# A change to a kernel

A Trainium2 kernel in raw Bass. Each change is traced through the code before it is run; then its result is given, and at the end why.

## The inputs

From the reference program:

~~~python
D_MODEL = 1024
BATCH = 1
SEQ = 256
DEPTH = 2
N_MIXERS = 4
ALPHA = (2 * DEPTH) ** 0.25
BETA = (8 * DEPTH) ** -0.25
LN_EPS = 1e-5
ML_HEADS = 4
ML_DV = D_MODEL // ML_HEADS
ML_DK = ML_DV // 2
ML_CHUNK = 64
ML_IN = 2 * ML_HEADS * ML_DK + 2 * D_MODEL + 4 * ML_HEADS
GLA_HEADS = 4
GLA_DK = D_MODEL // 2 // GLA_HEADS
GLA_DV = D_MODEL // GLA_HEADS
GLA_RANK = 16
GLA_TAU = 16.0
GLA_CHUNK = 32
GLA_IN = 2 * GLA_HEADS * GLA_DK + 2 * D_MODEL + 2 * GLA_RANK
LRU_WIDTH = D_MODEL
LRU_BLOCKS = 4
LRU_BW = LRU_WIDTH // LRU_BLOCKS
CONV_WIDTH = 4
LRU_C = 8.0
LRU_IN = 2 * LRU_WIDTH
MLA_HEADS = 8
MLA_NOPE = 128
MLA_ROPE = 64
MLA_DV = 128
MLA_Q_RANK = 384
MLA_KV_RANK = 256
MLA_IN = MLA_Q_RANK + MLA_KV_RANK + MLA_ROPE
ROPE_THETA = 10000.0
Q_BLOCK = 128
N_EXPERTS = 16
EXPERT_FF = 1024
CAPACITY_FACTOR = 2
N_MLSTM = (DEPTH - 0 + N_MIXERS - 1) // N_MIXERS
N_GLA = (DEPTH - 1 + N_MIXERS - 1) // N_MIXERS
N_LRU = (DEPTH - 2 + N_MIXERS - 1) // N_MIXERS
DEPTH_2 = 1
def setup_inputs(seed=0):
    out = dict(first_inputs(seed))
    for name, value in second_inputs(seed + 1).items():
        if name != "x":
            out[name + "_2"] = value
    return out
def setup_inputs(seed=0):
    import zlib
    import numpy as np
    out = dict(_drawn_inputs(seed))
    spreads = {}
    factors = {'mlstm_norm_g': 8.0,
     'gla_gate_b': 5.401,
     'gla_norm_g': 8.0,
     'attn_norm_2': 7.44,
     'ffn_norm_2': 3.907,
     'conv_b_2': 3.917,
     'final_norm_2': 2.865}
    for name, (base, spread) in spreads.items():
        noise = np.random.default_rng([zlib.crc32(name.encode()), seed]).standard_normal(out[name].shape)
        drawn = base * np.exp(spread * noise) if base else spread * noise
        out[name] = __import__('jax').numpy.asarray(drawn.astype(out[name].dtype))
    for name, factor in factors.items():
        out[name] = (out[name] * factor).astype(out[name].dtype)
    return out
~~~

## The kernel

This version passes the check below. Parts that the changes do not touch are left out, as marked.

~~~python
import math
from contextlib import ExitStack
import numpy as np
import concourse.bass as bass
from concourse import mybir
ALU = mybir.AluOpType
ACT = mybir.ActivationFunctionType
AX = mybir.AxisListType
F32 = mybir.dt.float32
U8 = mybir.dt.uint8
P = 128
S = 256
TT = S // P
D = 1024
KC = D // P
DEPTH = 2
ALPHA = (2 * DEPTH) ** 0.25
LN_EPS = 1e-5
RMS_EPS = 1e-6
BIG = 1e30
H = 4
DK = 128
DV = 256
VW = DV + 1
GLA_TAU = 16.0
RANK = 16
E = 16
CAP = 2 * S // E
EG = P // CAP
NG = E // EG
AH = 16
AD = 64
BUCKETS = 32
MAXDIST = 128
FF = 2816
FB = FF // P
UPT = FF // S
SLOTS = 8
TILE = 4096
TPE = 6
T_MLSTM = 0
T_MOE = [8, 112]
T_GLA = 104
T_QKV = 208
T_WO = 214
T_UP = 216
T_DOWN = T_UP + UPT
N_DOWN = (FB + 3) // 4
LEVELS = [64, 32, 16, 8, 4, 2, 1]
WROW = 3 * P
ROOM = 9600
ROOM_SLOTS = 2
ROOM_FREE = [T_MLSTM + 5, T_GLA + 5]
def ring_plan():
    slots, before = [], []
    last = {s: None for s in range(SLOTS)}
    for n in range(T_DOWN + N_DOWN):
        layer = next((i for i, base in enumerate(T_MOE) if base <= n < base + E * TPE), None)
        def freed(s):
            if s < SLOTS:
                return -1 if last[s] is None else last[s]
            had = last.get((layer, s))
            return ROOM_FREE[layer] + 0.5 if had is None else had
        s = min(range(SLOTS if layer is None else SLOTS + ROOM_SLOTS), key=freed)
        key = s if s < SLOTS else (layer, s)
        slots.append(s)
        before.append(last.get(key))
        last[key] = n
    return slots, before
SLOT_OF, TILE_BEFORE = ring_plan()
def constants():
# ... lines 72 to 74 left out
    after = np.where(i[:, None] > i[None, :], BIG, 0).astype(np.float32)
    before = np.where(i[:, None] < i[None, :], BIG, 0).astype(np.float32)
    slots = np.tile(np.arange(1, CAP + 1, dtype=np.float32), (P, 1))
    n = np.arange(DEPTH * E)
    logit_of = (i[:, None] % (DEPTH * E) == n[None, :]).astype(np.float32)
    main = np.concatenate([ident, flip, after, before, slots, logit_of], 1)
    masks = np.zeros((P, len(LEVELS), P), np.float32)
    for lv, L in enumerate(LEVELS):
        masks[:, lv] = (i[:, None] // L) == (i[None, :] // L ^ 1)
# ... lines 84 to 89 left out
    onehot = (np.arange(BUCKETS)[:, None] == bucket[None, :]).astype(np.float32)
    return main, masks.reshape(P, -1), onehot
def build(nc, t, out):
    with ExitStack() as ctx:
        build_in(nc, t, out, ctx)
def build_in(nc, t, out, ctx):
    def sem(name):
        return ctx.enter_context(nc.semaphore(name))
    def sbuf(name, cols, dt=F32):
        return ctx.enter_context(nc.sbuf_tensor(name, [P, cols], dt))
    ring = sbuf("weight_ring", SLOTS * TILE)
    consts = sbuf("consts", 4 * P + CAP + DEPTH * E)
    ident = consts[:, 0:P]
# ... lines 103 to 109 left out
    router_t = sbuf("router", DEPTH * KC * E)
    level_masks = sbuf("level_masks", 2 * len(LEVELS) * 64, U8)
    x_tok_t = sbuf("x_tok", TT * D)
    xT_t = sbuf("xT", KC * S)
# ... lines 114 to 124 left out
    def rooms(*sizes):
        at, got = 0, []
        for n in sizes:
            got.append(room[:, at:at + n])
            at += n
        assert at <= ROOM, at
        return got
    stats = small[:, 0:48].rearrange("p (n s) -> p n s", s=6)
    meanvar = small[:, 48:64].rearrange("p (n s) -> p n s", s=2)
# ... lines 134 to 164 left out
    gate_b_cols = small[:, 80:88]
    A = gb_t[:, :].rearrange("p (s h t) -> p s h t", s=TT, h=H)
    selg_t, aff_t, affT_t, work_t, picked_t, part_t, _ = rooms(S, 32, 256, 256, 256, S, 96)
    x_perm = acc_t[:, :].rearrange("p (t k n) -> p t k n", t=TT, k=KC)
    xin_t, exp_t = x_tok_t[:, 0:1024], x_tok_t[:, 1024:2048]
    sel_t, turned_t = xT_t[:, 0:1024], xT_t[:, 1024:1024 + 2 * S]
    hid, silu_g = xT_t[:, 1536:1536 + S], xT_t[:, 1792:1792 + S]
    xinT = xin_t.rearrange("p (k n) -> p k n", k=KC)
    sel = sel_t.rearrange("p (t n) -> p t n", t=TT)
    selg = selg_t.rearrange("p (t n) -> p t n", t=TT)
    hid_blocks = hid.rearrange("p (n k) -> p k n", k=KC)
    hidT = turned_t[:, 0:S].rearrange("p (k n) -> p k n", k=KC)
    selT = turned_t[:, S:2 * S]
    w_router = router_t[:, :].rearrange("p (k l n) -> p k l n", l=DEPTH, k=KC)
    aff = aff_t.rearrange("p (t e) -> p t e", t=TT)
    top8 = small[0:E, 160:192]
    row_max_r = small[:, 136:138]
    row_sum_r = small[:, 138:140]
    inv_sum_r = small[:, 140:142]
    aqk_t, av_t, prob_t, probT_t = rooms(16 * S, TT * D, 1536, 768)
    aqk = aqk_t.rearrange("p (n s) -> p n s", s=S)
    av = av_t.rearrange("p (t d) -> p t d", t=TT)
    probs = prob_t.rearrange("p (b n) -> p b n", b=4)
    probsT = probT_t.rearrange("p (b n) -> p b n", b=2)
    bias_flip = acc_t[:, :].rearrange("p (b h n) -> p b h n", b=2, h=4)
    neg_max = small[:, 192:200]
    prob_sum = small[:, 200:208]
    inv_prob = small[:, 208:216]
    rel_T = room[0:BUCKETS, 8900:8916]
    dist_hot = room[0:BUCKETS, 8400:8400 + S]
    bias_rows = room[0:AH, 8960:8960 + WROW]
    ffh_t, conv_t, convw_t, _ = rooms(FB * S, 2 * 1024, 4 * 2 * FB, 984)
    convrow_t = room[:, 8864:8864 + 4 * P]
    ffh = ffh_t.rearrange("p (n s) -> p n s", s=S)
    conv = conv_t.rearrange("p (b n s) -> p b n s", b=2, s=S)
    conv_cols = convw_t.rearrange("p (j n) -> p j n", j=4)
    conv_rows = convrow_t[0:2 * FB, :].rearrange("p (j n) -> p j n", j=4)
    square_sum = small[:, 156:158]
    half_squares = small[:, 244:248]
    PS = [ctx.enter_context(nc.psum_tensor(f"bank{i}", [P, 512], F32)) for i in range(8)]
    bias_dram = nc.dram_tensor("bias_rows_dram", (AH, WROW), F32, kind="Internal")
    landed = [sem(f"landed{i}") for i in range(SLOTS + ROOM_SLOTS)]
    tile_used = sem("tile_used")
    ident_landed = sem("ident_landed")
    const_landed = sem("const_landed")
    x_landed = [sem(f"x_landed{i}") for i in range(TT)]
    first_half_landed = sem("first_half_landed")
    small_landed = [sem(f"small_landed{i}") for i in range(6)]
    rows_landed = sem("rows_landed")
    gain_landed = sem("gain_landed")
    router_landed = sem("router_landed")
    ones_ready = sem("ones_ready")
    masks_ready = sem("masks_ready")
    tokens_ready = sem("tokens_ready")
    tr_done = sem("tr_done")
    tr_act, tr_dve = sem("tr_act"), sem("tr_dve")
    proj_act, proj_dve = sem("proj_act"), sem("proj_dve")
    piece_done = sem("piece_done")
    piece_out = sem("piece_out")
    gate_ready = sem("gate_ready")
    out_rows = sem("out_rows")
    var_ready = sem("var_ready")
    root_done = sem("root_done")
    x_sum = sem("x_sum")
    dve_seq, act_seq = sem("dve_seq"), sem("act_seq")
    zeros_ready = sem("zeros_ready")
    gates_zero = sem("gates_zero")
    gates_done = sem("gates_done")
    gates_biased = sem("gates_biased")
    gates_split = sem("gates_split")
    gate_soft = sem("gate_soft")
    gate_rows = sem("gate_rows")
    gate_columns = sem("gate_columns")
    gate_scalars = sem("gate_scalars")
    mb_done, scores_done = sem("mb_done"), sem("scores_done")
    spread_done = sem("spread_done")
    decay_done = sem("decay_done")
    weights_done = sem("weights_done")
    num_done = sem("num_done")
    head_out = sem("head_out")
    glr_done, glr_copied = sem("glr_done"), sem("glr_copied")
    glr_zero = sem("glr_zero")
    z_done, z_ready, z_soft = sem("z_done"), sem("z_ready"), sem("z_soft")
    b_ready = sem("b_ready")
    diffs_done = sem("diffs_done")
    decays_exp = sem("decays_exp")
    scaled_done = sem("scaled_done")
    prod_done = sem("prod_done")
    placed = sem("placed")
    diag_done, diag_placed = sem("diag_done"), sem("diag_placed")
    gla_out = sem("gla_out")
    logits_part, logits_copied = sem("logits_part"), sem("logits_copied")
    logits_done = sem("logits_done")
    router_max, aff_exp, aff_ready = (
        sem("router_max"), sem("aff_exp"), sem("aff_ready"))
    affT_done = sem("affT_done")
    slots_ready, slotsT_done = sem("slots_ready"), sem("slotsT_done")
    sel_ready = sem("sel_ready")
    alpha_x = sem("alpha_x")
    xin_done, xin_act, xin_dve = (
        sem("xin_done"), sem("xin_act"), sem("xin_dve"))
    selg_ready = sem("selg_ready")
    turned_copied = sem("turned_copied")
    exp_act, exp_dve = sem("exp_act"), sem("exp_dve")
    silu_done = sem("silu_done")
    hid_written, hid_done = sem("hid_written"), sem("hid_done")
    turned = sem("turned")
    comb_done = sem("comb_done")
    perm_ready, half_out, half_sum = sem("perm_ready"), sem("half_out"), sem("half_sum")
    relb_done, relb_copied, relb_stored = sem("relb_done"), sem("relb_copied"), sem("relb_stored")
    bias_landed = [sem("bias_landed0"), sem("bias_landed1")]
    s_done, max_done, probs_exp, p_ready = sem("s_done"), sem("max_done"), sem("probs_exp"), sem("p_ready")
    pt_done, pt_copied, o_done, o_copied = sem("pt_done"), sem("pt_copied"), sem("o_done"), sem("o_copied")
    convT_done, convT_copied = sem("convT_done"), sem("convT_copied")
    taps_done, conv_done, ff_silu, ff_ready = sem("taps_done"), sem("conv_done"), sem("ff_silu"), sem("ff_ready")
    last_half = sem("last_half")
    final_sum, final_square, final_total = sem("final_sum"), sem("final_square"), sem("final_total")
    final_root, final_rows = sem("final_root"), sem("final_rows")
    out_landed = sem("out_landed")
    def slot(n):
        s = SLOT_OF[n]
        if s < SLOTS:
            return ring[:, s * TILE:(s + 1) * TILE]
        at = ROOM - (SLOTS + ROOM_SLOTS - s) * TILE
        return room[:, at:at + TILE]
    def landings(n):
        twice = range(T_UP, T_DOWN)
        return 16 * sum(2 if m in twice else 1 for m in range(n + 1) if SLOT_OF[m] == SLOT_OF[n])
    def arrived(pe, n):
        pe.wait_ge(landed[SLOT_OF[n]], landings(n))
    class Chain:
        def __init__(self, eng, s):
            self.eng, self.s, self.n = eng, s, 0
        def link(self, ins):
            self.n += 1
            ins.then_inc(self.s, 1)
            self.eng.wait_ge(self.s, self.n)
    N_LEVELS = len(LEVELS) + 1
    def moved(ap, offset, *dims):
        return bass.AP(ap.tensor, ap.offset + offset, [ap.ap[0], *dims])
    U_X0, U_Y0, U_M0, U_X1, U_Y1, U_M1, U_ATT, U_FFN, U_OUT = range(9)
    def tokens_count(use, tt):
        if use == U_ATT:
            return TT * (use - 1) + 2 * (tt + 1)
        return TT * (use - 1 + (use >= U_ATT)) + tt + 1
    def taken(stage, i):
        return (0, 4, 6)[stage] + i + 1
    def pieces_before(layer):
        return 4 * layer
    HEAD_NORMS, LAYER_NORMS, RMS_NORMS = (0, 3), (1, 2, 4, 5), (6, 7, 8)
    def root_count(n, tt):
        if n in (LAYER_NORMS[3], RMS_NORMS[0]):
            return TT * LAYER_NORMS[3] + 2 * tt + (1 if n == LAYER_NORMS[3] else 2)
        return TT * n + tt + 1
    def var_count(n, tt):
        return TT * n + tt + 1
    block = ctx.enter_context(nc.Block())
    @block.sync
    def _(sp):
        def free(n):
            if TILE_BEFORE[n] is not None:
                sp.wait_ge(tile_used, TILE_BEFORE[n] + 1)
            elif SLOT_OF[n] >= SLOTS:
                sp.wait_ge(tokens_ready, tokens_count(U_Y0 if n < T_GLA else U_Y1, TT - 1))
        def load(n, src, dst=None):
            free(n)
            sp.dma_start(slot(n) if dst is None else dst, src).then_inc(landed[SLOT_OF[n]], 16)
        def columns(n, w, first, count):
            v = w.rearrange("(k p) n -> p k n", p=P)
            for j in range(count):
                load(n + j, v[:, :, first + 512 * j:first + 512 * (j + 1)],
                     slot(n + j).rearrange("p (k n) -> p k n", k=KC))
        def experts(layer):
            ws = [t[w][layer].rearrange("e (p r k) n -> e r p (k n)", p=P, k=4)
                  for w in ("moe_w_gate", "moe_w_up", "moe_w_down")]
            for i in range(E * TPE):
                e, c = divmod(i, TPE)
                load(T_MOE[layer] + i, ws[c // 2][e, c % 2])
        for tt in range(TT):
            sp.dma_start(x_tok[:, tt], t["x"][0, tt * P:(tt + 1) * P]).then_inc(x_landed[tt], 16)
            if tt == 0:
                sp.dma_start(ident, t["const_main"][:, 0:P]).then_inc(ident_landed, 16)
        w_in = t["mlstm_w_in"][0].rearrange("(k p) n -> p k n", p=P)
        for c, s_ in ((0, first_half_landed), (S, landed[0])):
            sp.dma_start(slot(0).rearrange("p (k n) -> p k n", k=KC)[:, :, c:c + S], w_in[:, :, c:c + S]
                         ).then_inc(s_, 16)
        columns(T_MLSTM + 1, t["mlstm_w_in"][0], 512, 1)
        sp.wait_ge(gates_zero, 1)
        sp.dma_start(wgate, w_in[:, :, 3072:3088]).then_inc(small_landed[0], 16)
        sp.dma_start(gate_bias[0:16], t["mlstm_gate_b"][0].rearrange("a b (c o) -> (a b c) o", o=1)
                     ).then_inc(small_landed[0], 16)
        sp.dma_start(rel_T, t["rel_bias_2"].rearrange("h b -> b h"), allow_slow_non_contiguous=True
                     ).then_inc(small_landed[1], 16)
        sp.dma_start(dist_hot, t["const_onehot"]).then_inc(small_landed[1], 16)
        sp.dma_start(consts[:, P:], t["const_main"][:, P:]).then_inc(const_landed, 16)
        columns(T_MLSTM + 2, t["mlstm_w_in"][0], 1024, 4)
        columns(T_MLSTM + 6, t["mlstm_w_out"][0], 0, 2)
        experts(0)
        columns(T_GLA, t["gla_w_in"][0], 2 * H * DK, 1)
        columns(T_GLA + 1, t["gla_w_in"][0], 0, 2)
        columns(T_GLA + 3, t["gla_w_in"][0], 2 * H * DK + 512, 3)
        columns(T_GLA + 6, t["gla_w_out"][0], 0, 2)
        experts(1)
        columns(T_QKV, t["w_qkv_2"][0], 2 * D, 1)
        columns(T_QKV + 1, t["w_qkv_2"][0], 0, 4)
        columns(T_QKV + 5, t["w_qkv_2"][0], 2 * D + 512, 1)
        columns(T_WO, t["w_o_2"][0], 0, 2)
        up = t["w_up_2"][0].rearrange("(k p) (h n) -> p k h n", p=P, h=2)
        for i in range(UPT):
            n = T_UP + i
            free(n)
            dst = slot(n).rearrange("p (k h n) -> p k h n", k=KC, h=2)
            for h in range(2):
                sp.dma_start(dst[:, :, h, :], up[:, :, h, S * i:S * (i + 1)]).then_inc(landed[SLOT_OF[n]], 16)
        down = t["w_down_2"][0].rearrange("(k p) n -> p k n", p=P)
        for i in range(N_DOWN):
            n = T_DOWN + i
            k = min(4, FB - 4 * i)
            load(n, down[:, 4 * i:4 * i + k, :], slot(n)[:, 0:k * D].rearrange("p (k n) -> p k n", k=k))
        for i in range(2 * TT):
            tt, c = i // 2, slice(512 * (i % 2), 512 * (i % 2 + 1))
            sp.wait_ge(final_rows, i + 1)
            sp.dma_start(out[0, tt * P:(tt + 1) * P, c], acc[:, tt, c]).then_inc(out_landed, 16)
        sp.wait_ge(out_landed, 16 * 2 * TT)
    @block.gpsimd
    def _(pool):
        def row(dst, src, s):
            pool.dma_start(dst, src.partition_broadcast(P)).then_inc(s, 16)
        def norm_rows(g, b):
            row(gain_row, g, rows_landed)
            row(bias_row, b, rows_landed)
# ... lines 396 to 401 left out
        nc.gpsimd.memset(bias_rows[:, S:WROW], -BIG).then_inc(ones_ready, 1)
        pool.wait_ge(landed[0], 16)
        masks_f32 = acc_t[:, 0:2 * len(LEVELS) * 64]
        pool.dma_start(masks_f32, t["const_masks"]).then_inc(small_landed[2], 16)
        row(ng_t[:, :], t["mlstm_norm_g"][0], gain_landed)
        for layer in range(DEPTH):
# ... lines 408 to 416 left out
        def output_gate(layer, part):
            pool.wait_ge(piece_out, pieces_before(layer) + (4 if layer else 0) + 2 + part)
            pool.wait_ge(gain_landed, 16 * (layer + 1))
            c = slice(512 * min(part, 1), 512 * min(part, 1) + 512)
            for i in (range(TT) if part == 0 else (part - 1,)):
                last = nc.gpsimd.tensor_tensor(gate[:, i, c], gate[:, i, c], ng_t[:, c], ALU.mult)
            last.then_inc(gate_ready, 1)
        def moe_small(layer, u_moe):
            for tt in range(TT):
                pool.wait_ge(tokens_ready, tokens_count(u_moe, tt))
                nc.gpsimd.tensor_copy(x_perm[:, tt], x_tok[:, tt].rearrange("p (n k) -> p k n", k=KC)
                                      ).then_inc(perm_ready, 1)
            norm_rows(t["ln_g"][layer, 1], t["ln_b"][layer, 1])
# ... lines 430 to 445 left out
        HS = H * S
# ... lines 447 to 479 left out
        for g in range(AH // 4):
            if g >= 2:
                pool.wait_ge(s_done, 4 * (g - 1))
            src = bass.AP(bias_dram, 4 * g * WROW, [[1, P], [WROW, 4], [1, S]])
            pool.dma_start(bias_flip[:, g % 2], src).then_inc(bias_landed[g % 2], 16)
    @block.tensor
    def _(pe):
        mm = nc.tensor.matmul
        turn = nc.tensor.transpose
        def keep_busy(n, bank, left=consts[:, 0:P], right=consts[:, 0:S]):
            for _ in range(n):
                mm(bank[:, 0:S], left, right, start=True, stop=True, skip_group_check=True)
        def turn_tile(src, use, i):
            if use == U_X0:
                pe.wait_ge(x_landed[i], 16)
# ... lines 495 to 497 left out
            for k in range(KC):
                last = turn(PS[2 * i + k // 4][:, (k % 4) * P:(k % 4 + 1) * P], src[:, i, k * P:(k + 1) * P], ident)
                if k % 4 == 3:
                    last.then_inc(tr_done, 1)
            pe.wait_ge(tr_act, 3 * use + 2 + i)
            if i == 1:
                pe.wait_ge(tr_dve, use + 1)
        def transposes(src, use, between=0):
            for i in range(TT):
                turn_tile(src, use, i)
                if i == 0:
                    keep_busy(between, PS[3])
        def project(n, stage, i, channel_tiles):
# ... lines 511 to 513 left out
            else:
                arrived(pe, n)
            w = slot(n).rearrange("p (k n) -> p k n", k=KC)
            if i >= 2:
                pe.wait_ge(proj_act, taken(stage, i - 2))
                pe.wait_ge(proj_dve, taken(stage, i - 2))
            if i in channel_tiles:
                for c in range(4):
                    if n == 0 and c == 2:
                        arrived(pe, n)
                    for k in range(KC):
                        last = mm(PS[b0 + c // 2][:, (c % 2) * S:(c % 2 + 1) * S], w[:, k, c * P:(c + 1) * P],
# ... lines 526 to 532 left out
        def piece(layer, n, p, bank, chunks=range(KC)):
            if p % 2 == 0 and chunks[0] == 0:
                arrived(pe, n)
            w = slot(n).rearrange("p (k n) -> p k n", k=KC)
            tt = p % 2
            for k in chunks:
                last = mm(bank[:, :], xT[:, k, tt * P:(tt + 1) * P], w[:, k, :],
                          start=(k == 0), stop=(k == KC - 1), skip_group_check=True)
            if chunks[-1] < KC - 1:
                return
            last.then_inc(piece_done, 1)
            if p % 2 == 1:
                pe.wait_ge(piece_done, pieces_before(layer) + p + 1)
                pe.sem_inc(tile_used, 1)
        def out_project(n, use=None):
            for j in range(2):
                if j == 1 or use is None:
                    arrived(pe, n + j)
                w = slot(n + j).rearrange("p (k n) -> p k n", k=KC)
                for tt in range(TT):
                    if j == 0 and use is not None:
                        turn_tile(acc, use, tt)
                        if tt == 0:
                            arrived(pe, n)
                    for k in range(KC):
                        last = mm(PS[4 + 2 * tt + j][:, :], xT[:, k, tt * P:(tt + 1) * P], w[:, k, :],
                                  start=(k == 0), stop=(k == KC - 1))
                    if j == 1 and tt == 0:
                        last.then_inc(out_rows, 1)
                last.then_inc(tile_used, 1)
        def mlstm():
# ... lines 564 to 567 left out
            pe.wait_ge(small_landed[1], 32)
            mm(PS[7][0:AH, 0:S], rel_T, dist_hot, start=True, stop=True).then_inc(relb_done, 1)
            pe.wait_ge(small_landed[0], 32)
            pe.wait_ge(gates_zero, 1)
            for k in range(KC):
                q = k % 4
                last = mm(PS[4][32 * q:32 * q + 32, 0:S], wgate_t[:, 16 * k:16 * k + 32], xT[:, k, :],
                          start=(k < 4), stop=(k >= 4), skip_group_check=True)
            last.then_inc(gates_done, 1)
            pe.wait_ge(gates_biased, 1)
            pe.wait_ge(const_landed, 16)
            for d in range(2):
                for kind in range(2):
                    c = 4 * (2 * d + kind)
                    last = mm(PS[5 + kind][0:H, d * S:(d + 1) * S], logit_of[:, c:c + H], gates_all,
                              start=True, stop=True)
            last.then_inc(gates_split, 1)
            for i in range(1, 4):
                project(T_MLSTM + i, 0, i, (0, 1))
                if i == 1:
                    pe.wait_ge(gate_rows, 1)
                    pe.wait_ge(relb_copied, 1)
                    for q, rows in enumerate((row_a, row_m)):
                        for d in range(2):
                            for tt in range(TT):
                                c = ((q * 2 + d) * 2 + tt) * H
                                last = turn(PS[7][:, c:c + H], rows[:, d * S + tt * P:d * S + (tt + 1) * P],
                                            ident[0:H, 0:H])
                    last.then_inc(gate_columns, 1)
# ... lines 597 to 600 left out
            def head_scores(h):
# ... lines 602 to 604 left out
                for d in range(2):
                    last = mm(PS[4][:, d * S:(d + 1) * S], pick, row_max[:, d * S:(d + 1) * S], start=True, stop=True)
                last.then_inc(mb_done, 1)
                if h >= 1:
                    pe.wait_ge(weights_done, h)
                for s in range(TT):
                    last = mm(PS[6][:, s * S:(s + 1) * S], kT[:, h * S + s * P:h * S + (s + 1) * P],
                              qT[:, h * S:(h + 1) * S], start=True, stop=True)
                last.then_inc(scores_done, 1)
            def head_sums(h):
# ... lines 615 to 626 left out
            def gate_piece(p, first, last):
                if p >= 2 and first == 0:
                    pe.wait_ge(piece_out, p - 1)
                piece(0, T_MLSTM + 4 + p // 2, p, PS[5 + 2 * (p % 2)], range(first, last))
# ... lines 631 to 645 left out
        def gla():
# ... lines 647 to 651 left out
            for k in range(KC):
                q = k % 4
                last = mm(PS[4][32 * q:32 * q + 32, 0:S], wglr[:, k, :], xT[:, k, :],
                          start=(k < 4), stop=(k >= 4), skip_group_check=True)
            last.then_inc(glr_done, 1)
            piece(1, T_GLA, 1, PS[1])
# ... lines 658 to 662 left out
            for n in range(2 * H):
                last = mm(PS[4 + n // 2][:, (n % 2) * S:(n % 2 + 1) * S],
                          gate_w_sb[:, n // H, (n % H) * P:(n % H + 1) * P], glrT, start=True, stop=True)
            last.then_inc(z_done, 1)
            project(T_GLA + 2, 1, 1, (0, 1))
# ... lines 668 to 672 left out
            for tt in range(TT):
                for h in range(H):
                    c = h * S + tt * P
                    last = mm(PS[2 + tt][:, h * P:(h + 1) * P], kT[:, c:c + P], qT[:, c:c + P], start=True, stop=True)
                last.then_inc(diag_done, 1)
            pe.wait_ge(diag_placed, 1)
            pe.wait_ge(z_ready, 1)
            def fill(first, last):
                while first < last:
                    n, k = 3 + first // KC, first % KC
                    stop = min(KC, k + last - first)
                    if k == 0 and n >= 5:
                        pe.wait_ge(piece_out, pieces_before(1) + n - 1)
                    piece(1, T_GLA + 3 + (n - 2) // 2, n, PS[2 + n % 2], range(k, stop))
                    first += stop - k
            for m in range(2 * N_LEVELS):
# ... lines 689 to 695 left out
                for c in range(2):
                    for h in (2 * x, 2 * x + 1):
                        tq = 1 - c if lv == 0 else c
                        at = (2 * c + h % 2) * P
                        last = mm(PS[x][:, at:at + P], qk_dec[:, 1, h * S + c * P:h * S + (c + 1) * P],
                                  qk_dec[:, 0, h * S + tq * P:h * S + (tq + 1) * P], start=True, stop=True)
                last.then_inc(prod_done, 1)
            pe.wait_ge(placed, 2 * N_LEVELS)
# ... lines 704 to 709 left out
                last.then_inc(gla_out, 1)
            keep_busy(10, PS[0])
            out_project(T_GLA + 6, U_Y1)
        def moe(layer, use):
            transposes(x_tok, use, 7)
            pe.wait_ge(router_landed, 16 * DEPTH)
            for k in range(KC):
                q = k % 4
                last = mm(PS[0][q * DEPTH * E:(q + 1) * DEPTH * E, 0:S],
                          w_router[:, k].rearrange("p l n -> p (l n)"), xT[:, k, :],
                          start=(k < 4), stop=(k >= 4), skip_group_check=True)
            last.then_inc(logits_part, 1)
            pe.wait_ge(logits_copied, layer + 1)
            for tt in range(TT):
                last = mm(PS[1][:, tt * E:(tt + 1) * E], part_t[:, tt * P:(tt + 1) * P],
                          logit_of[:, layer * E:(layer + 1) * E], start=True, stop=True)
            last.then_inc(logits_done, 1)
            keep_busy(2, PS[0])
            pe.wait_ge(aff_ready, layer + 1)
            for tt in range(TT):
                last = turn(PS[2][0:E, tt * P:(tt + 1) * P], aff[:, tt, :], ident)
            last.then_inc(affT_done, 1)
            keep_busy(11, PS[0])
            pe.wait_ge(slots_ready, layer + 1)
            for tt in range(TT):
                last = turn(PS[3][:, tt * E:(tt + 1) * E], picked_t[0:E, tt * P:(tt + 1) * P], ident[0:E, 0:E])
            last.then_inc(slotsT_done, 1)
            pe.wait_ge(sel_ready, 2 * layer + 1)
            base, n0, m0 = T_MOE[layer], E * layer, NG * layer
            pe.wait_ge(alpha_x, layer + 1)
            pe.wait_ge(perm_ready, TT * (layer + 1))
            def gather(g, quarter):
                for k in (2 * quarter, 2 * quarter + 1):
                    at = (2 * (quarter // 2) + k % 2) * P
                    for tt in range(TT):
                        last = mm(PS[quarter % 2][:, at:at + P], x_perm[:, tt, k, :],
                                  sel[:, tt, g * P:(g + 1) * P], start=(tt == 0), stop=(tt == TT - 1))
                last.then_inc(xin_done, 1)
            for e in range(E):
                g, j = divmod(e, EG)
                n, m = n0 + e, m0 + g
                def tile(c):
                    arrived(pe, base + TPE * e + c)
                    return slot(base + TPE * e + c).rearrange("p (k n) -> p k n", k=4)
                def up_products(c, r, bank):
                    if e == E - 1 and c == 2:
                        keep_busy(4, PS[0])
                    w = tile(c + r)
                    for k in range(4):
                        if j == 0 and c == 0 and k % 2 == 0:
                            pe.wait_ge(xin_dve if k else xin_act, 2 * m + r + 1)
                        for q in range(4):
                            last = mm(bank[q * CAP:(q + 1) * CAP, 0:S],
                                      xinT[:, 4 * r + k, j * CAP:(j + 1) * CAP],
                                      w[:, k, q * S:(q + 1) * S],
                                      start=(r == 0 and k == 0), stop=(r == 1 and k == 3),
                                      skip_group_check=True)
                    last.then_inc(tile_used, 1)
                if j == 0:
                    gather(g, 0)
                    gather(g, 1)
                pe.wait_ge(silu_done, n + 1)
                up_products(0, 0, PS[2])
                if j == 0:
                    gather(g, 2)
                    gather(g, 3)
                up_products(0, 1, PS[2])
                pe.wait_ge(hid_done, n + 1)
                for r in range(2):
                    up_products(2, r, PS[3])
                pe.wait_ge(selg_ready, n + 1)
                pe.wait_ge(silu_done, n + 2)
                for tt in range(TT):
                    last = turn(PS[2][:, S + tt * P:S + (tt + 1) * P], selg[:, tt], ident)
                last.then_inc(turned, 1)
                pe.wait_ge(hid_done, n + 2)
                for r in range(2):
                    if e == E - 1:
                        keep_busy(4, PS[3])
                    w = tile(4 + r)
                    for i in range(2):
                        for k in range(4):
                            last = mm(PS[i][k * CAP:(k + 1) * CAP, :], hidT[:, 4 * r + k, :],
                                      w[:, k, i * 512:(i + 1) * 512],
                                      start=(r == 0), stop=(r == 1), skip_group_check=True)
                        if r == 1 and i == 0:
                            last.then_inc(half_out, 1)
                    last.then_inc(tile_used, 1)
                pe.wait_ge(turned_copied, n + 1)
                pe.wait_ge(exp_act, n + 1)
                for tt in range(TT):
                    for i in range(2):
                        if tt == 0 and i == 1:
                            pe.wait_ge(exp_dve, n + 1)
                        last = mm(PS[4 + 2 * tt + i][:, :], selT[:, tt * P:(tt + 1) * P],
                                  exp_t[:, i * 512:(i + 1) * 512], start=False, stop=True,
                                  skip_group_check=True)
                        if e == E - 1 and i == 0:
                            last.then_inc(half_sum, 1)
                    last.then_inc(comb_done, 1)
        def attention():
            keep_busy(13, PS[0])
            for tt in range(TT):
                turn_tile(acc, U_ATT, tt)
                if tt == 0:
                    arrived(pe, T_QKV)
                w = slot(T_QKV).rearrange("p (k n) -> p k n", k=KC)
                for k in range(KC):
                    last = mm(PS[4 + tt][:, :], xT[:, k, tt * P:(tt + 1) * P], w[:, k, :],
                              start=(k == 0), stop=(k == KC - 1))
            last.then_inc(tile_used, 1)
            for i in range(1, 6):
                project(T_QKV + i, 2, i, range(1, 5))
            pe.wait_ge(proj_act, taken(2, 5))
            pe.wait_ge(proj_dve, taken(2, 5))
            def scores(pair):
                if pair >= 2:
                    pe.wait_ge(probs_exp, 2 * pair - 2)
                if pair % 2 == 0:
                    pe.wait_ge(bias_landed[(pair // 2) % 2], 16 * (pair // 4 + 1))
                heads = (2 * pair, 2 * pair + 1)
                for q0, q1, at, n in ((0, P, 0, P), (P, S, P, S)):
                    for h in heads:
                        mm(PS[2 + h % 4][:, at:at + n], flip, bias_flip[:, (h // 4) % 2, h % 4, S - n:S],
                           start=True, stop=False, skip_group_check=True)
                    for h in heads:
                        r = slice(AD * (h % 2), AD * (h % 2 + 1))
                        last = mm(PS[2 + h % 4][:, at:at + n], aqk[r, pair, q0:q1], aqk[r, 8 + pair, 0:n],
                                  start=False, stop=True, skip_group_check=True)
                        if q0 == P:
                            last.then_inc(s_done, 1)
            def turn_probs(h):
                pe.wait_ge(p_ready, h + 1)
                if h >= 2:
                    pe.wait_ge(pt_copied, h - 1)
                b, pr = PS[6 + h % 2], probs[:, h % 4]
                for c in range(3):
                    last = turn(b[:, c * P:(c + 1) * P], pr[:, c * P:(c + 1) * P], ident)
                last.then_inc(pt_done, 1)
            def values(pair):
# ... lines 850 to 852 left out
                for tt in range(TT):
                    for h in (2 * pair, 2 * pair + 1):
                        r = slice(AD * (h % 2), AD * (h % 2 + 1))
                        b, pT = PS[pair % 2], probsT[:, h % 2]
                        last = mm(b[r, tt * P:S], av[:, tt, h * AD:(h + 1) * AD],
                                  pT[:, 0:S] if tt == 0 else pT[:, S:S + P], start=(tt == 0), stop=(tt == 1),
                                  skip_group_check=True)
                        if tt == 1:
                            last.then_inc(o_done, 1)
# ... lines 862 to 872 left out
        def ffn():
            def up(n, bank_pair, tokens):
                w = slot(n).rearrange("p (k n) -> p k n", k=KC)
                for c in range(4):
                    at = (c % 2) * S
                    for k in range(KC):
                        last = mm(PS[bank_pair + c // 2][:, at + tokens.start:at + tokens.stop],
                                  w[:, k, c * P:(c + 1) * P], xT[:, k, tokens],
                                  start=(k == 0), stop=(k == KC - 1), skip_group_check=True)
                return last
            for tt in range(TT):
                turn_tile(acc, U_FFN, tt)
                if tt == 0:
                    arrived(pe, T_UP)
                last = up(T_UP, 0, slice(tt * P, (tt + 1) * P))
            last.then_inc(tile_used, 1)
            pe.wait_ge(small_landed[4], 64)
# ... lines 890 to 892 left out
            for i in range(1, UPT):
                n = T_UP + i
                arrived(pe, n)
                if i >= 3:
                    pe.wait_ge(conv_done, i - 2)
                up(n, 2 * (i % 3), slice(0, S)).then_inc(tile_used, 1)
            pe.wait_ge(conv_done, (UPT - 3) // 3 * 3 + 3)
            for i in range(N_DOWN):
                n = T_DOWN + i
                pe.wait_ge(ff_ready, min(2 * i + 2, UPT))
                arrived(pe, n)
                w = slot(n).rearrange("p (k n) -> p k n", k=4)
                ks = range(4 * i, min(4 * i + 4, FB))
                for tt in range(TT):
                    by_half = i == N_DOWN - 1 and tt == 1
                    for k, j in ([(k, j) for j in range(2) for k in ks] if by_half
                                 else [(k, j) for k in ks for j in range(2)]):
                        last = mm(PS[4 + 2 * tt + j][:, :], ffh[:, k, tt * P:(tt + 1) * P],
                                  w[:, k - 4 * i, j * 512:(j + 1) * 512], start=(k == 0), stop=(k == FB - 1))
                        if by_half and (k, j) == (FB - 1, 0):
                            last.then_inc(last_half, 1)
                    if i == N_DOWN - 1 and tt == 0:
                        last.then_inc(out_rows, 1)
                last.then_inc(tile_used, 1)
# ... lines 917 to 925 left out
    def _(act):
# ... lines 927 to 929 left out
        def copy_turned(use, tt):
            for b in ((0, 1), (2,))[tt]:
                act.wait_ge(tr_done, 4 * use + b + 1)
                half = 4 * (b % 2)
                f(xT[:, half:half + 4, tt * P:(tt + 1) * P], PS[b][:, :].rearrange("p (k n) -> p k n", k=4), ACT.Copy
                  ).then_inc(tr_act, 1)
        def copy_transposes(use):
            for tt in range(TT):
                copy_turned(use, tt)
# ... lines 939 to 954 left out
        def take_values(n, bank):
            act.wait_ge(piece_done, pieces_before(1) + n + 1)
            f(v_aug[:, n % 2, 2 * (n // 2):2 * (n // 2 + 1), 0:DV], bank[:, :].rearrange("p (h w) -> p h w", w=DV),
              ACT.Copy).then_inc(piece_out, 1)
        def take_gate(first, n, bank, fn):
            act.wait_ge(piece_done, first + n + 1)
            c = slice((n // 2) * 512, (n // 2 + 1) * 512)
            if n == 0:
                f(gate[:, 0, c], bank[:, :], ACT.Copy).then_inc(piece_out, 1)
            elif n >= 2:
                f(gate[:, n % 2, c], bank[:, :], fn).then_inc(piece_out, 1)
            else:
                act.wait_ge(piece_out, first + n)
                f(gate[:, 0, c], gate[:, 0, c], fn)
                f(gate[:, 1, c], bank[:, :], fn).then_inc(piece_out, 1)
        def root(norm, tt, heads=1):
            c = slice(tt * heads, (tt + 1) * heads)
            act.wait_ge(var_ready, var_count(norm, tt))
            f(deviation[:, c], meanvar[:, c, 1], ACT.Sqrt, bias=ln_eps).then_inc(root_done, 1)
        def roots(norm, heads=1):
            for tt in range(TT):
                root(norm, tt, heads)
# ... lines 977 to 1053 left out
        def moe(layer, use):
# ... lines 1055 to 1068 left out
            for e in range(E):
                g, j = divmod(e, EG)
                n, m = n0 + e, m0 + g
                if j == 0:
                    for half in range(2):
                        act.wait_ge(xin_done, 4 * m + 2 * half + 1)
                        f(xin_t[:, 512 * half:512 * half + S], PS[0][:, S * half:S * (half + 1)], ACT.Copy
                          ).then_inc(xin_act, 1)
                act.wait_ge(tile_used, base + TPE * e + 2)
                act.wait_ge(hid_done, n + 1)
                f(silu_g, PS[2][:, 0:S], ACT.Silu).then_inc(silu_done, 1)
# ... lines 1080 to 1091 left out
        def rms_root(u, tt):
            c, r = slice(tt, tt + 1), slice(2 + tt, 3 + tt)
            act.wait_ge(x_sum, TT * u + tt + 1)
            link(f(acc[:, tt], x_tok[:, tt], ACT.Square, accum_out=square_sum[:, c]))
            f(deviation[:, r], square_sum[:, c], ACT.Sqrt, scale=1.0 / D, bias=rms_eps).then_inc(root_done, 1)
# ... lines 1097 to 1101 left out
            def exps(h):
                act.wait_ge(max_done, h + 1)
                if h >= 4:
                    act.wait_ge(pt_done, h - 3)
                b, c = PS[2 + h % 4], 2 * (h % 4)
                f(probs[:, h % 4, 0:P], b[:, 0:P], ACT.Exp, bias=neg_max[:, c:c + 1],
                  accum_out=prob_sum[:, c:c + 1])
                f(probs[:, h % 4, P:P + S], b[:, P:P + S], ACT.Exp, bias=neg_max[:, c + 1:c + 2],
                  accum_out=prob_sum[:, c + 1:c + 2]).then_inc(probs_exp, 1)
# ... lines 1111 to 1120 left out
        def ffn():
# ... lines 1122 to 1127 left out
            def taps(i):
                act.wait_ge(tile_used, T_UP + i + 1)
                if i >= 2:
                    act.wait_ge(ff_ready, i - 1)
                for c in range(4):
                    n = 2 * i + c % 2 + FB * (c // 2)
                    last = f(conv[:, i % 2, c], PS[2 * (i % 3) + c // 2][:, (c % 2) * S:(c % 2 + 1) * S],
                             ACT.Identity, scale=conv_cols[:, 2, n:n + 1], bias=conv_cols[:, 3, n:n + 1])
                last.then_inc(taps_done, 1)
# ... lines 1137 to 1152 left out
        def final_deviation(tt):
            act.wait_ge(final_total, tt + 1)
            f(deviation[:, 2 + tt:3 + tt], square_sum[:, tt:tt + 1], ACT.Sqrt, scale=1.0 / D, bias=rms_eps
              ).then_inc(final_root, 1)
# ... lines 1157 to 1164 left out
    def _(dve):
# ... lines 1166 to 1168 left out
        def copy_transposes(use):
            dve.wait_ge(tr_done, 4 * use + 4)
            v.tensor_copy(xT[:, 4:8, P:S], PS[3][:, :].rearrange("p (k n) -> p k n", k=4)).then_inc(tr_dve, 1)
        def take_projection(stage, n, i):
# ... lines 1173 to 1186 left out
            last.then_inc(proj_dve, 1)
        def head_norm(layer, tt, src):
            n0 = tt * H
            dve.wait_ge(root_done, root_count(HEAD_NORMS[layer], tt))
# ... lines 1191 to 1200 left out
            last.then_inc(tokens_ready, 1)
        def layer_norm(use, tt, first_half_done=False):
            halves = [PS[4 + 2 * tt][:, :], PS[5 + 2 * tt][:, :]]
            for j in ((1,) if first_half_done else (0, 1)):
# ... lines 1205 to 1222 left out
            def add(tt, j):
                return v.scalar_tensor_tensor(PS[4 + 2 * tt + j][:, :], x_tok[:, tt, j * 512:(j + 1) * 512], ALPHA,
                                              PS[4 + 2 * tt + j][:, :], ALU.mult, ALU.add)
# ... lines 1226 to 1248 left out
            def along(ap, d):
                r = ap[:, d * S:(d + 1) * S]
                return r if d == 0 else r[:, ::-1]
# ... lines 1252 to 1274 left out
            def weigh(h):
                dve.wait_ge(decay_done, h + 1)
                dve.wait_ge(scores_done, h + 1)
                w, sc = decay[:, h % 2], PS[6]
                for d, c, n, q in ((0, 0, 256, 0), (0, 256, 128, 384), (1, 0, 128, 0), (1, 128, 256, 256)):
                    last = v.tensor_tensor(w[:, d, c:c + n], w[:, d, c:c + n], sc[:, q:q + n], ALU.mult)
                last.then_inc(weights_done, 1)
# ... lines 1282 to 1345 left out
            def scale(m):
                x = m % 2
                if m >= 2:
                    dve.wait_ge(prod_done, m - 1)
                for w in range(2):
                    dve.wait_ge(decays_exp, 2 * m + w + 1)
                    c = w * H * S + 512 * x
                    v.tensor_tensor(qk_dec[:, w, 512 * x:512 * (x + 1)], qkT_t[:, c:c + 512],
                                    PS[4 + 2 * x + w][:, :], ALU.mult).then_inc(scaled_done, 1)
# ... lines 1355 to 1381 left out
                def out_of(h):
                    return PS[4 + 2 * tt + h // 2][:, (h % 2) * DV:(h % 2 + 1) * DV]
# ... lines 1384 to 1394 left out
        def rms(u, tt, gain):
            n = 2 + tt
            dve.wait_ge(root_done, root_count(RMS_NORMS[u], tt))
            link(v.reciprocal(inv_spread[:, n:n + 1], deviation[:, n:n + 1]))
            if tt == 0:
                dve.wait_ge(*((gain_landed, 48), (rows_landed, 32 * 4 + 16), (gain_landed, 64))[u])
            v.scalar_tensor_tensor(acc[:, tt], x_tok[:, tt], inv_spread[:, n:n + 1], gain,
                                   ALU.mult, ALU.mult).then_inc(tokens_ready, 1)
        def moe(layer, use):
            copy_transposes(use)
            dve.wait_ge(logits_done, layer + 1)
            v.tensor_reduce(row_max_r, PS[1][:, 0:TT * E].rearrange("p (t e) -> p t e", t=TT), AX.X, ALU.max,
                            negate=True).then_inc(router_max, 1)
            dve.wait_ge(aff_exp, layer + 1)
            link(v.reciprocal(inv_sum_r, row_sum_r))
# ... lines 1410 to 1432 left out
            for e in range(E):
# ... lines 1434 to 1447 left out
                dve.wait_ge(silu_done, n + 2)
                dve.wait_ge(tile_used, base + TPE * e + 4)
                v.tensor_tensor(hid, silu_g, PS[3][:, 0:S], ALU.mult).then_inc(hid_written, 1)
                dve.wait_ge(hid_written, n + 1)
                v.transpose(hidT, hid_blocks).then_inc(hid_done, 1)
                dve.wait_ge(tile_used, base + TPE * e + 6)
                dve.wait_ge(comb_done, 2 * n + 1)
                v.tensor_copy(exp_t[:, 512:1024], PS[1][:, :]).then_inc(exp_dve, 1)
# ... lines 1456 to 1464 left out
        def add_to_stream(u, n, gain):
            for tt in range(TT):
                if tt == 0:
                    dve.wait_ge(out_rows, u + 2)
                else:
                    dve.wait_ge(tile_used, n + 1)
                for j in range(2):
                    dst = x_tok[:, tt, j * 512:(j + 1) * 512]
                    last = v.tensor_tensor(dst, dst, PS[4 + 2 * tt + j][:, :], ALU.add)
                last.then_inc(x_sum, 1)
                dve.wait_ge(x_sum, TT * u + tt + 1)
                rms(u, tt, gain)
# ... lines 1477 to 1480 left out
            def maxima(h):
                dve.wait_ge(s_done, h + 1)
                b, c = PS[2 + h % 4], 2 * (h % 4)
                v.tensor_reduce(neg_max[:, c:c + 1], b[:, 0:P], AX.X, ALU.max, negate=True)
                v.tensor_reduce(neg_max[:, c + 1:c + 2], b[:, P:P + S], AX.X, ALU.max, negate=True
                                ).then_inc(max_done, 1)
            def divide(h):
                dve.wait_ge(probs_exp, h + 1)
                c, pr = 2 * (h % 4), probs[:, h % 4]
                link(v.reciprocal(inv_prob[:, c:c + 2], prob_sum[:, c:c + 2]))
                v.tensor_scalar(pr[:, 0:P], pr[:, 0:P], inv_prob[:, c:c + 1], None, ALU.mult)
                v.tensor_scalar(pr[:, P:P + S], pr[:, P:P + S], inv_prob[:, c + 1:c + 2], None, ALU.mult
                                ).then_inc(p_ready, 1)
# ... lines 1494 to 1508 left out
        def copy_heads(pair):
            dve.wait_ge(o_done, 2 * pair + 2)
            v.tensor_copy(xT[:, pair, :], PS[pair % 2][:, 0:S]).then_inc(o_copied, 1)
# ... lines 1512 to 1514 left out
            def convolve(i):
                dve.wait_ge(taps_done, i + 1)
                for back in (1, 2):
                    for c in range(4):
                        n = 2 * i + c % 2 + FB * (c // 2)
                        u = PS[2 * (i % 3) + c // 2][:, (c % 2) * S:(c % 2 + 1) * S - back]
                        dst = conv[:, i % 2, c, back:S]
                        last = v.scalar_tensor_tensor(dst, u, conv_cols[:, 2 - back, n:n + 1], dst, ALU.mult, ALU.add)
                    if back == 1:
                        link(last)
                last.then_inc(conv_done, 1)
# ... lines 1526 to 1535 left out
            def add(tt, j):
                c = slice(512 * j, 512 * (j + 1))
                v.tensor_tensor(x_tok[:, tt, c], x_tok[:, tt, c], PS[4 + 2 * tt + j][:, :], ALU.add
                                ).then_inc(final_sum, 1)
            def total(tt):
                dve.wait_ge(final_square, 2 * tt + 2)
                v.tensor_tensor(square_sum[:, tt:tt + 1], half_squares[:, 2 * tt:2 * tt + 1],
                                half_squares[:, 2 * tt + 1:2 * tt + 2], ALU.add).then_inc(final_total, 1)
            def scale(tt, j):
                c = slice(512 * j, 512 * (j + 1))
                v.scalar_tensor_tensor(acc[:, tt, c], x_tok[:, tt, c], inv_spread[:, 2 + tt:3 + tt], ng_t[:, c],
                                       ALU.mult, ALU.mult).then_inc(final_rows, 1)
# ... lines 1548 to 1572 left out
_INS = ["x", "mlstm_w_in", "mlstm_gate_b", "mlstm_norm_g", "mlstm_w_out", "gla_w_in", "gla_gate_w",
# ... lines 1574 to 1576 left out
def kernel(**inputs):
# ... lines 1578 to 1583 left out
    tensors = {name: nc.dram_tensor(f"in_{name}", a.shape, mybir.dt.from_np(a.dtype), kind="ExternalInput").ap()
               for name, a in arrays.items()}
    out = nc.dram_tensor("out_x", (1, S, D), F32, kind="ExternalOutput").ap()
# ... lines 1587 to 1590 left out
~~~

## The check

Each version is built for the chip and then run in the instruction-level simulator with its race detector on. The run must end, and the outputs must be finite and agree with the reference within bounds. A version can fail by a data race, a semaphore race, a deadlock, NaN or inf, wrong values, a read of memory that it has not written, or a refusal by the build. The simulator fills memory that was never written with NaN and refuses most reads of bytes that still belong to an earlier tile.

## Change 1, to the kernel above

~~~diff
--- before.py
+++ after.py
@@ -288,10 +288,11 @@
         at = ROOM - (SLOTS + ROOM_SLOTS - s) * TILE
         return room[:, at:at + TILE]
     def landings(n):
-        twice = range(T_UP, T_DOWN)
-        return 16 * sum(2 if m in twice else 1 for m in range(n + 1) if SLOT_OF[m] == SLOT_OF[n])
-    def arrived(pe, n):
-        pe.wait_ge(landed[SLOT_OF[n]], landings(n))
+        def twice(m):
+            return T_UP <= m < T_DOWN or any(base <= m < base + E * TPE for base in T_MOE)
+        return 16 * sum(2 if twice(m) else 1 for m in range(n + 1) if SLOT_OF[m] == SLOT_OF[n])
+    def arrived(pe, n, first_half=False):
+        pe.wait_ge(landed[SLOT_OF[n]], landings(n) - (16 if first_half else 0))
     class Chain:
         def __init__(self, eng, s):
             self.eng, self.s, self.n = eng, s, 0
@@ -339,7 +340,11 @@
                   for w in ("moe_w_gate", "moe_w_up", "moe_w_down")]
             for i in range(E * TPE):
                 e, c = divmod(i, TPE)
-                load(T_MOE[layer] + i, ws[c // 2][e, c % 2])
+                n, src = T_MOE[layer] + i, ws[c // 2][e, c % 2]
+                free(n)
+                for h in range(2):
+                    rows = slice(2 * h * D, 2 * (h + 1) * D)
+                    sp.dma_start(slot(n)[:, rows], src[:, rows]).then_inc(landed[SLOT_OF[n]], 16)
         for tt in range(TT):
             sp.dma_start(x_tok[:, tt], t["x"][0, tt * P:(tt + 1) * P]).then_inc(x_landed[tt], 16)
             if tt == 0:
@@ -749,7 +754,7 @@
                 g, j = divmod(e, EG)
                 n, m = n0 + e, m0 + g
                 def tile(c):
-                    arrived(pe, base + TPE * e + c)
+                    arrived(pe, base + TPE * e + c, first_half=True)
                     return slot(base + TPE * e + c).rearrange("p (k n) -> p k n", k=4)
                 def up_products(c, r, bank):
                     if e == E - 1 and c == 2:
@@ -758,6 +763,8 @@
                     for k in range(4):
                         if j == 0 and c == 0 and k % 2 == 0:
                             pe.wait_ge(xin_dve if k else xin_act, 2 * m + r + 1)
+                        if k == 2:
+                            arrived(pe, base + TPE * e + c + r)
                         for q in range(4):
                             last = mm(bank[q * CAP:(q + 1) * CAP, 0:S],
                                       xinT[:, 4 * r + k, j * CAP:(j + 1) * CAP],
@@ -789,6 +796,8 @@
                     w = tile(4 + r)
                     for i in range(2):
                         for k in range(4):
+                            if i == 0 and k == 2:
+                                arrived(pe, base + TPE * e + 4 + r)
                             last = mm(PS[i][k * CAP:(k + 1) * CAP, :], hidT[:, 4 * r + k, :],
                                       w[:, k, i * 512:(i + 1) * 512],
                                       start=(r == 0), stop=(r == 1), skip_group_check=True)
~~~

### Trace

1. The hunks in order.
 - `landings`: tiles in both MoE ranges now count 32 instead of 16, and `arrived` gains `first_half`, which lowers the threshold by 16. Touches the thresholds on `landed[0..9]`.
 - `experts`: one `load` becomes `free(n)` plus two SP DMAs on columns 0:2048 and 2048:4096 of the slot. Both increment `landed[SLOT_OF[n]]` by 16.
 - `tile(c)` in PE `moe`: waits with `first_half=True`.
 - `up_products`: full wait at `k == 2`.
 - Down products: full wait at `i == 0 and k == 2`.

2. Counts. Is the new `twice` consistent with the increments? `T_MOE = [8, 112]` with `E * TPE` = 96 covers tiles 8..103 and 112..207. `T_GLA` = 104 and `T_QKV` = 208 stay outside. Tiles 216..226 keep their two DMAs. Tile 0 puts only its second DMA on `landed[0]`; the other goes to `first_half_landed`. So `landings(0)` = 16 is right, and Pool's `pool.wait_ge(landed[0], 16)` still names tile 0.

3. Ring by hand. After tiles 0..7, slots 0..7 hold last = 0..7, and the room slots read 5.5 for layer 0. Tiles 8..13 take slots 0..5, tiles 14 and 15 take slots 8 and 9, 16 and 17 take 6 and 7, and 18 takes slot 0. For slot 0: `landings(8)` = 16+32 = 48, with first-half threshold 32. `landings(18)` = 80, with first-half threshold 64. Slot 8: `landings(14)` = 32, first half 16. For a later tile such as 208 the sum includes each MoE tile on its slot twice, matching the 32 issued. No wait is above what is ever sent, so the counting causes no hang.

4. Shapes. `ws[c // 2][e, c % 2]` is [128, 4096] from `e r p (k n)`, with k = 4 and n = 1024. `rows` is 0:2048 for h = 0 and 2048:4096 for h = 1. In the slot view `(k n)` with k = 4, the first half is exactly k = 0, 1 and the second k = 2, 3. Each DMA has 128 partitions and 8 KiB runs on SP, which is legal. All 4096 columns are written.

5. Slot reuse. `free(n)` stands before both DMAs, once, and waits for `tile_used` of the earlier occupant, or for `tokens_ready` at the first use of a room slot. The occupant's `tile_used` increment sits on its last matmul, at k = 3 for the up tiles and i = 1, k = 3 for the down tiles. Both matmuls come after the full wait, so both DMAs of the old tile have landed before the new ones are issued. Increments of different tiles on one slot are therefore ordered, and the `landed` base is settled (16 before tile 8, 48 before tile 18).

6. Reads of the second half. In `up_products` the wait at `k == 2` is `arrived(pe, base + TPE * e + c + r)`, the same tile as `tile(c + r)`. For c = 2, r = 1, e = 0 in layer 0 that is tile 11 in both. In the down loop, `base + TPE * e + 4 + r` equals `tile(4 + r)`. For i = 0, k = 0 and 1 use columns below 2048, k = 2 comes after the full wait, and i = 1 follows it in PE program order. A full wait needs all 32 increments of the tile, so no mixture can satisfy it early. These reads close.

7. Reads of the first half. Does the wait at base+16 name the first DMA? For tile 8, SP issues
`sp.dma_start(slot(n)[:, rows], src[:, rows]).then_inc(landed[SLOT_OF[n]], 16)`
for h = 0 and then h = 1, with nothing between. `landed[0]` stands at 16. PE waits for 32 and then reads `w[:, 0, ...]` and `w[:, 1, ...]`, columns 0:2048.
With 128 partitions each DMA uses 16 SDMA engines, and each engine adds +1 as its own share lands. The Trainium skill's DMA page states that completion on an issuing queue is not FIFO per issuing engine, and that two DMAs in flight on one semaphore can let a wait pass before the first has fully landed, because the later one's early engines fill the count.
For example, if engines 0..7 finish both halves (+16) while engines 8..15 have finished none, `landed[0]` reads 32 while partitions 64..127 of columns 0:2048 are still unwritten by tile 8. The matmul at k = 0 contracts over all 128 partitions and reads them.

8. Does any other wait order the halves? Between the two DMAs SP has no wait; `free(n)` precedes both. On PE, the waits near the read are `xin_act`, `xin_dve`, `silu_done` and `hid_done`, which come from ACT and DVE work and none from the DMA. In `up_products`, the `k == 2` wait comes after the matmuls on k = 0 and 1. Nothing closes it.

9. Comparison with the code's other paired DMAs. Tiles from `T_UP` put two DMAs on one semaphore, but `arrived` asks for the full 32. `small_landed[0]` and `small_landed[1]` are waited at 32, with two DMAs each. Tile 0, the only place that reads after half a tile, has a distinct `first_half_landed`. So the intermediate threshold on a shared semaphore is new with this change, and it is met at every one of the 192 MoE tiles.

10. Class of the fault. The wait at base+16 can be satisfied by increments from the h = 0 DMA, the h = 1 DMA, or both: a wait that different increments can meet. The stale read in step 7 is its consequence, a read unordered with a DMA write. The ambiguity is met at the first such wait, tile 8 at 32 on `landed[0]`, before the matmul behind it reads. Values could still be right if the simulator finishes the halves in order, but the race detector is on, and the ambiguity is structural.

11. Deadlock check on the added waits. SP issues both halves without depending on PE past `free(n)`, which names an earlier tile, so the full wait at k = 2 depends on nothing behind it. The lines of `moe` on ACT and DVE use `tile_used` counts, which still get one increment per tile. No hang.

12. Weighing. Counts, shapes, slot reuse and the full waits hold. The half-tile wait shares its semaphore with a second DMA in flight, and this occurs on every MoE tile on every schedule. The forecast is a semaphore race, with a reported data race on the slot's first half as the second possibility, and a pass only if same-queue DMAs are treated as completing in order.

Verdict before the run: it fails with a semaphore race (chance of passing: 10 in 100).

### Result

The version failed with a semaphore race.

~~~text
SemaphoreRace: PE (I-1269) waits for semaphore $100 landed0 >= 32, which can be met by SP (I-71) (incremented it to 32) and also by SP (I-72) (incremented it to 48): on hardware the wait may pass after either.
~~~

## Trying a fix

Steps 7 and 10 found this fault. `landed0 >= 32` is the first-half wait for tile 8; (I-71) and (I-72) match its two half loads, reaching 32 and 48. A repair must give first halves their own semaphore per slot, at all 192 MoE tiles, restoring 16 on `landed`.

~~~diff
--- before.py
+++ after.py
@@ -205,4 +205,5 @@
     bias_dram = nc.dram_tensor("bias_rows_dram", (AH, WROW), F32, kind="Internal")
     landed = [sem(f"landed{i}") for i in range(SLOTS + ROOM_SLOTS)]
+    half_landed = [sem(f"half_landed{i}") for i in range(SLOTS + ROOM_SLOTS)]
     tile_used = sem("tile_used")
     ident_landed = sem("ident_landed")
@@ -289,9 +290,14 @@
         return room[:, at:at + TILE]
     def landings(n):
-        def twice(m):
-            return T_UP <= m < T_DOWN or any(base <= m < base + E * TPE for base in T_MOE)
-        return 16 * sum(2 if twice(m) else 1 for m in range(n + 1) if SLOT_OF[m] == SLOT_OF[n])
+        twice = range(T_UP, T_DOWN)
+        return 16 * sum(2 if m in twice else 1 for m in range(n + 1) if SLOT_OF[m] == SLOT_OF[n])
+    def half_landings(n):
+        return 16 * sum(any(base <= m < base + E * TPE for base in T_MOE)
+                        for m in range(n + 1) if SLOT_OF[m] == SLOT_OF[n])
     def arrived(pe, n, first_half=False):
-        pe.wait_ge(landed[SLOT_OF[n]], landings(n) - (16 if first_half else 0))
+        if first_half:
+            pe.wait_ge(half_landed[SLOT_OF[n]], half_landings(n))
+        else:
+            pe.wait_ge(landed[SLOT_OF[n]], landings(n))
     class Chain:
         def __init__(self, eng, s):
@@ -345,5 +351,5 @@
                 for h in range(2):
                     rows = slice(2 * h * D, 2 * (h + 1) * D)
-                    sp.dma_start(slot(n)[:, rows], src[:, rows]).then_inc(landed[SLOT_OF[n]], 16)
+                    sp.dma_start(slot(n)[:, rows], src[:, rows]).then_inc((landed if h else half_landed)[SLOT_OF[n]], 16)
         for tt in range(TT):
             sp.dma_start(x_tok[:, tt], t["x"][0, tt * P:(tt + 1) * P]).then_inc(x_landed[tt], 16)
~~~

Each half now has its own count: tile 8 waits for 16 on `half_landed[0]`, then 32 on `landed[0]`. PE waits for both before `tile_used` lets SP refill the slot, so later increments follow both waits. Later tiles count one `landed` increment per MoE tile. The main risk is ten more semaphores: with `landed0` numbered 100 and about 127 printed names, they should still fit within 256. A pass is likely. Chance of passing: 90 in 100.

The patched version passed the check.

The run bears out that the wait for each half of a MoE tile now has a single DMA to meet it, and that ten further semaphores, beside the 125 that the printed lines create, fit. It was the simulator's run; the patched version was not run on a chip. The patch cures the fault: both half loads, the early start at k = 0 and 1 and the full wait at `k == 2` stay, and no wait was added. A semaphore for the first halves was not the only possible repair, as the "must" above has it: SP could instead have waited for the first half to land before it issued the second, which would have kept the two from being in flight together.

## Why change 1 failed

The rule is in the message: a wait that either of two unordered increments can meet is a semaphore race. The DMA page of the Trainium skill gives the physical ground: each engine posts its own +1, so a later DMA's early engines can fill the count. Before the change one DMA brought each MoE tile, and `arrived` waited for its full count. By that rule a chip could read stale rows; this was not run.

The trace in hindsight. The forecast was right. Step 7 decided it, with step 8 showing that no other wait orders the halves and step 10 naming the first such wait. The recounted thresholds of step 3 hold for the failing version: 48 and 32 for tile 8, 80 and 64 for tile 18; so do the 192 tiles of step 9. Step 9's remark that tile 0 is read after half a tile rests partly on left-out lines of `project`: the printed ones show the wait on `landed[0]` at `c == 2`, not a wait on `first_half_landed`. Likewise, step 11's view of ACT and DVE rests partly on left-out lines of `moe`. The result settles step 12's doubt: the check does not treat DMAs of one queue as finishing in order.

To carry over. When one DMA is split in two so that a reader can start on the first part, check that no increment of the second DMA can meet the early wait. Either the first part has a semaphore that the second does not increment, or the second DMA's increments are ordered after the early wait or after the first DMA's increments. A partial count on a semaphore shared by both in flight does not say which part landed.
